# A change to a kernel

A Trainium2 kernel in Tile. Each change is traced through the code before it is run; then its result is given, and at the end why.

## The inputs

From the reference program:

~~~python
D_MODEL = 1024
BATCH = 1
SEQ = 1024
DEPTH = 2
HEAD_DIM = 64
NORM_EPS = 1e-6
A_HEADS = 8
A_WIDTH = A_HEADS * HEAD_DIM
LORA_W = 64
LORA_A = 64
LNX_EPS = 64e-5
B_GROUPS = 8
B_GROUP_DIM = 64
B_WIDTH = B_GROUPS * B_GROUP_DIM
CHUNK = 128
GMLP_LN_EPS = 1e-5
EVEN_MIX = A_WIDTH + B_WIDTH
SHIFT_W = 3 * A_WIDTH + LORA_W + LORA_A
EVEN_IN = SHIFT_W + 2 * B_WIDTH + EVEN_MIX
C_HEADS = 16
C_KV_HEADS = 2
C_GROUP = C_HEADS // C_KV_HEADS
WINDOW = 128
ODD_MIX = C_HEADS * HEAD_DIM
KV_W = C_KV_HEADS * HEAD_DIM
ODD_IN = ODD_MIX + 2 * KV_W + ODD_MIX
N_EVEN = (DEPTH + 1) // 2
N_ODD = DEPTH // 2
kernel_name = "hybrid_rwkv7_gmlp_swa_adaln"
_drawn_inputs = setup_inputs
def setup_inputs(seed: int = 0) -> dict:
    key = jax.random.key(seed)
    ks = jax.random.split(key, 32)
    f32 = jnp.float32
    nrm = lambda k, shape, s: (jax.random.normal(k, shape, f32) * s).astype(f32)
    D = D_MODEL
    return {
        "x": nrm(ks[0], (BATCH, SEQ, D), 1.0),
        "c": nrm(ks[1], (BATCH, D), 1.0),
        "ada_w": nrm(ks[2], (DEPTH, D, 3 * D), 0.2 * D ** -0.5),
        "ada_b": nrm(ks[3], (DEPTH, 3 * D), 0.1),
        "norm_g": 1.0 + nrm(ks[4], (DEPTH, D), 0.02),
        "e_w_in": nrm(ks[5], (N_EVEN, D, EVEN_IN), D ** -0.5),
        "e_mu": jax.random.uniform(ks[6], (N_EVEN, SHIFT_W), f32),
        "e_w0": -0.5 + nrm(ks[7], (N_EVEN, A_WIDTH), 0.5),
        "e_w_up": nrm(ks[8], (N_EVEN, LORA_W, A_WIDTH), 0.5 * LORA_W ** -0.5),
        "e_a0": nrm(ks[9], (N_EVEN, A_WIDTH), 0.5),
        "e_a_up": nrm(ks[10], (N_EVEN, LORA_A, A_WIDTH), 0.5 * LORA_A ** -0.5),
        "e_k_k": 0.85 + nrm(ks[11], (N_EVEN, A_WIDTH), 0.05),
        "e_k_a": 1.0 + nrm(ks[12], (N_EVEN, A_WIDTH), 0.05),
        "e_r_k": nrm(ks[13], (N_EVEN, A_HEADS, HEAD_DIM), 0.1),
        "e_lnx_g": 1.0 + nrm(ks[14], (N_EVEN, A_WIDTH), 0.02),
        "e_lnx_b": nrm(ks[15], (N_EVEN, A_WIDTH), 0.02),
        "e_sg_ln_g": 1.0 + nrm(ks[16], (N_EVEN, B_WIDTH), 0.02),
        "e_sg_ln_b": nrm(ks[17], (N_EVEN, B_WIDTH), 0.02),
        "e_sg_w": nrm(ks[18], (N_EVEN, B_GROUPS, CHUNK, CHUNK), CHUNK ** -0.5),
        "e_sg_b": 1.0 + nrm(ks[19], (N_EVEN, B_GROUPS, CHUNK), 0.02),
        "e_w_out": nrm(ks[20], (N_EVEN, EVEN_MIX, D), EVEN_MIX ** -0.5),
        "o_w_in": nrm(ks[21], (N_ODD, D, ODD_IN), D ** -0.5),
        "o_sinks": nrm(ks[22], (N_ODD, C_HEADS), 0.5),
        "o_w_out": nrm(ks[23], (N_ODD, ODD_MIX, D), ODD_MIX ** -0.5),
        "final_g": 1.0 + nrm(ks[24], (D,), 0.02),
    }
def setup_inputs(seed=0):
    import zlib
    import numpy as np
    out = dict(_drawn_inputs(seed))
    spreads = {}
    factors = {'norm_g': 8.0,
     'e_w0': 28.672,
     'e_w_up': 64.0,
     'e_a0': 3.509,
     'e_a_up': 3.916,
     'e_k_k': 64.0,
     'e_k_a': 8.0,
     'e_r_k': 3.348,
     'e_lnx_g': 64.0,
     'e_lnx_b': 181.674,
     'e_sg_ln_g': 64.0,
     'e_sg_ln_b': 64.0,
     'e_sg_b': 64.0,
     'o_sinks': 200.0,
     'final_g': 22.121,
     'e_sg_w': 3.733,
     'o_w_in': 8.0,
     'o_w_out': 8.0}
    for name, (base, spread) in spreads.items():
        noise = np.random.default_rng([zlib.crc32(name.encode()), seed]).standard_normal(out[name].shape)
        drawn = base * np.exp(spread * noise) if base else spread * noise
        out[name] = __import__('jax').numpy.asarray(drawn.astype(out[name].dtype))
    for name, factor in factors.items():
        out[name] = (out[name] * factor).astype(out[name].dtype)
    return out
~~~

## The kernel

This version passes the check below. Parts that the changes do not touch are left out, as marked.

~~~python
import math
from contextlib import ExitStack
import numpy as np
import concourse.bacc as _bacc
import concourse.bass as bass
import concourse.tile as tile
from concourse import mybir
from concourse._compat import with_exitstack
F32 = mybir.dt.float32
F32R = mybir.dt.float32r
BF16 = mybir.dt.bfloat16
AF = mybir.ActivationFunctionType
# ... lines 13 to 16 left out
P = 128
# ... lines 18 to 39 left out
for _name, _w in (
    ("ident", 128), ("cblk", 128), ("oblk", 128), ("sel", 2), ("mr", 64), ("ma", 64),
    ("lt16", 128), ("m01", 2), ("bm", 2), ("tri", 128), ("alibi", 256),
# ... lines 43 to 49 left out
LAT = {"debt": 0.7, "share": 0.4, "p1": 2.31, "uw": 3.0, "mq": 4.0, "f0": 0.5, "sv0": 4.0, "wo": 2.31, "x1": 6.0, "yf": 7.85, "fetch": 3.85, "unit_norm": 12.0, "c81": 4.0, "qt1": 1.5, "bkt": 1.0, "qt2": 20.0, "qt3": 1.65, "qt4": 1.77, "qt5": 1.2, "qt6": 1.0, "yn": 12.0, "gm_tail1": 1.0, "gm_tail2": 12.0, "lnb": 1.0, "do_ada1": 5.25, "pick1": 0.5, "hop": 1.3, "ada": 8.0}
def _consts():
    c = np.zeros((P, NCON), np.float32)
    def put(name, a):
        c[:, CONSTS[name]:CONSTS[name] + a.shape[1]] = a
# ... lines 55 to 69 left out
    put("m01", np.stack([lane == 0, lane == 1], 1))
# ... lines 71 to 79 left out
def tile_kernel(ctx, tc, x, cons, par, rows, ada, ada0, ew, wup, sgw, sgb, ewo, ow, owo, out, dbg=None):
# ... lines 81 to 90 left out
    def cost(lhsT, rhs):
        n = math.prod(rhs.shape[1:])
        m = math.prod(lhsT.shape[1:])
# ... lines 94 to 99 left out
    def transpose(out, in_, ident):
        clock[0] += 512 / 2400.0
        return nc.tensor.transpose(out, in_, ident)
    V = nc.vector
# ... lines 104 to 106 left out
    wp = ctx.enter_context(tc.tile_pool(name="wp", bufs=2))
# ... lines 108 to 110 left out
    ps = pes.enter_context(tc.tile_pool(name="ps", bufs=2, space=PSUM, reuse_waits="tile"))
# ... lines 112 to 114 left out
        return ps.tile([P, HT], F32, name=name, tag="m", bufs=2)
    def pg(name):
        return ps.tile([P, HT], F32, name=name, tag="g", bufs=1)
    def psc(name):
        return ps.tile([P, HT], F32, name=name, tag="sc", bufs=1)
    def pM():
        return ps.tile([P, HT], F32, name="pM", tag="M", bufs=1)
# ... lines 122 to 137 left out
    V.tensor_scalar(out=ommu, in0=prm[:, COLS["mu"]:COLS["mu"] + 13], scalar1=-1.0, scalar2=1.0, op0=ALU.mult, op1=ALU.add)
    w0h = der[:, 13:17]
    V.tensor_scalar(out=w0h, in0=prm[:, COLS["w0"]:COLS["w0"] + 4], scalar1=0.5, scalar2=None, op0=ALU.mult)
    a0h = der[:, 17:21]
    V.tensor_scalar(out=a0h, in0=prm[:, COLS["a0"]:COLS["a0"] + 4], scalar1=0.5, scalar2=None, op0=ALU.mult)
    kah = der[:, 21:25]
    V.tensor_scalar(out=kah, in0=prm[:, COLS["ka"]:COLS["ka"] + 4], scalar1=0.5, scalar2=None, op0=ALU.mult)
    omka = der[:, 25:29]
    V.tensor_scalar(out=omka, in0=kah, scalar1=-1.0, scalar2=1.0, op0=ALU.mult, op1=ALU.add)
    rkh = der[:, 29:33]
    V.tensor_scalar(out=rkh, in0=prm[:, COLS["rk"]:COLS["rk"] + 4], scalar1=0.5, scalar2=None, op0=ALU.mult)
    lgh = der[:, 33:37]
    V.tensor_scalar(out=lgh, in0=prm[:, COLS["lg"]:COLS["lg"] + 4], scalar1=0.5, scalar2=None, op0=ALU.mult)
    lbh = der[:, 37:41]
    V.tensor_scalar(out=lbh, in0=prm[:, COLS["lb"]:COLS["lb"] + 4], scalar1=0.5, scalar2=None, op0=ALU.mult)
# ... lines 153 to 155 left out
    V.scalar_tensor_tensor(out=cth, in0=cth, scalar=1.0, in1=prm[:, 0:8], op0=ALU.add, op1=ALU.mult)
    V.tensor_scalar(out=cond, in0=cth, scalar1=0.5, scalar2=None, op0=ALU.mult)
# ... lines 158 to 166 left out
        V.tensor_tensor(out=dst, in0=pt[:, 0:nn], in1=prm[:, base:base + nn], op=ALU.add)
# ... lines 168 to 174 left out
        V.tensor_tensor(out=st[:, 2:3], in0=st[:, 0:1], in1=st[:, 1:2], op=ALU.add)
        V.tensor_scalar(out=st[:, 2:3], in0=st[:, 2:3], scalar1=1.0 / D, scalar2=NORM_EPS, op0=ALU.mult, op1=ALU.add)
        G.tensor_tensor(out=st[:, 3:4], in0=st[:, 2:3], in1=nhalf[:, 0:1], op=ALU.pow)
        return st[:, 3:4]
    def h_block(layer, xn, h, c0, pool, pf, bufs, tag):
        hi, lo = h[c0 // HT]
        sl = slice(c0 % HT, c0 % HT + P)
        for g in range(2):
            gs = slice(g * 4, g * 4 + 4)
# ... lines 184 to 194 left out
        raws = [wp.tile([P, 4, P], F32, name="wraw", tag="wraw", bufs=3) for g in range(2)]
# ... lines 196 to 200 left out
    def wsplit(raws, pace=True, E=G):
        hi = wp.tile([P, KC, P], F32R, name="whi", tag="whi", bufs=2)
        lo = wp.tile([P, KC, P], F32R, name="wlo", tag="wlo", bufs=2)
        for g in range(2):
            gs = slice(g * 4, g * 4 + 4)
# ... lines 206 to 241 left out
    BOOST = 1000000
# ... lines 243 to 253 left out
        V.scalar_tensor_tensor(out=dst[:, 1:HT], in0=pt[:, 0:HT - 1], scalar=PC("mu", n), in1=dst[:, 1:HT], op0=ALU.mult, op1=ALU.add)
# ... lines 255 to 259 left out
    def lora_evac(half, pt):
        sl = slice(half * HT, (half + 1) * HT)
# ... lines 262 to 275 left out
    with tc.tile_pool(name="st0", bufs=1, side="right", reuse_waits="tile") as sp, tc.manual_schedule(engines={nc.tensor.engine}):
# ... lines 277 to 295 left out
        def wpiece(i, g):
            gs = slice(g * 4, g * 4 + 4)
# ... lines 298 to 301 left out
        def ada_first(q):
# ... lines 303 to 317 left out
            ks2 = slice(2 * q, 2 * q + 2)
# ... lines 319 to 341 left out
        pts = [pproj("p0"), pproj("p1"), pM(), ps.tile([P, HT], F32, name="py", tag="y", bufs=1)]
# ... lines 343 to 392 left out
    gl = gls.enter_context(tc.tile_pool(name="gl", bufs=1, reuse_waits="tile"))
    res = ExitStack()
    u0 = res.enter_context(tc.tile_pool(name="u0", bufs=1, side="right", reuse_waits="tile"))
    rsol = res.enter_context(tc.tile_pool(name="rsol", bufs=1, side="right", reuse_waits="tile"))
    rcon = rsol.tile([P, NC1 - NC0], F32, name="rcon")
# ... lines 398 to 400 left out
    Z = rsol.tile([P, 8, P], F32, name="Z")
# ... lines 402 to 405 left out
    rows2 = (slice(0, 64), slice(64, 128))
    def utile(u, shape, name):
        return (u1 if u % 2 else u0).tile(shape, F32, name=name, tag=name, bufs=1)
    def tmp(nm, tag="t", bufs=5):
        return (lp if tag == "tp" else rt).tile([P, HT], F32, name=nm, tag=tag, bufs=bufs)
    def norm_scale(pt, sq, scale, eps, op0, op1, nm, pool):
        S.activation(sq, pt, AF.Square)
        st = pool.tile([P, 8], F32, name="ns" + nm, tag="ns" + nm, bufs=2)
        V.tensor_reduce(out=st, in_=sq.rearrange("p (a b) -> p a b", b=64), axis=AX.X, op=ALU.add)
        V.tensor_scalar(out=st, in0=st, scalar1=scale, scalar2=eps, op0=op0, op1=op1)
        iv = pool.tile([P, 8], F32, name="ni" + nm, tag="ni" + nm, bufs=2)
        G.tensor_tensor(out=iv, in0=st, in1=nhalf[:, 0:8], op=ALU.pow)
        V.tensor_tensor(out=sq.rearrange("p (a b) -> p a b", b=64), in0=pt.rearrange("p (a b) -> p a b", b=64), in1=iv.unsqueeze(2).to_broadcast([P, 8, 64]), op=ALU.mult)
    def front(un):
        j, half = un // 2, un % 2
        kS, rS, vS = ks.pop(un)
        ls = slice(half * HT, (half + 1) * HT)
        cj = slice(j * P, (j + 1) * P)
# ... lines 424 to 427 left out
        pw = pM()
# ... lines 429 to 440 left out
        V.tensor_tensor(out=f, in0=kS, in1=f, op=ALU.mult)
# ... lines 442 to 447 left out
            transpose(pt[:, b * P:(b + 1) * P], kkn[:, b * P:(b + 1) * P], ident)
        sq = tmp("sqk")
        norm_scale(pt, sq, 1e-24, None, ALU.max, ALU.bypass, "k", rt)
        yield LAT["unit_norm"]
        pb = pm("kb")
        for b in range(4):
            transpose(pb[:, b * P:(b + 1) * P], sq[:, b * P:(b + 1) * P], ident)
        S.activation(kkn, pb, AF.Copy)
        kk8 = c8(kkn)
        f8 = c8(f)
        e28 = c8(E2)
        BK = rsol.tile([P, 8, P], F32, name="BK", tag="BK", bufs=1)
        V.tensor_tensor(out=BK[0:64, :, 64:128], in0=f8[0:64], in1=e28[0:64], op=ALU.mult)
        V.tensor_tensor(out=BK[64:128, :, 0:64], in0=f8[64:128], in1=e28[64:128], op=ALU.mult)
        V.scalar_tensor_tensor(out=tha, in0=tha, scalar=1.0, in1=E2, op0=ALU.add, op1=ALU.mult)
        aE8 = c8(tha)
        V.scalar_tensor_tensor(out=BK[0:64, :, 0:64], in0=kk8[0:64], scalar=0.5, in1=aE8[0:64], op0=ALU.mult, op1=ALU.mult)
        V.scalar_tensor_tensor(out=BK[64:128, :, 64:128], in0=kk8[64:128], scalar=0.5, in1=aE8[64:128], op0=ALU.mult, op1=ALU.mult)
        qb = tmp("qb")
        S.activation(qb, rS, AF.Copy, scale=rkh[:, j:j + 1])
        G.tensor_tensor(out=qb, in0=qb, in1=f, op=ALU.mult)
        qh = [rt.tile([P, HT], F32R, name="qh", tag="t", bufs=5) for n in range(2)]
        S.activation(qh[0], qb, AF.Copy)
        G.tensor_tensor(out=qh[1], in0=qb, in1=qh[0].bitcast(F32), op=ALU.subtract)
        pre[0] = un + 1
        yield lambda: scanned[0] >= un - 1
        AR = utile(un, [P, 2, 8, 64], "AR")
        e18 = c8(E1)
        V.scalar_tensor_tensor(out=AR[:, 0, :, 1:64], in0=kk8[:, :, 1:64], scalar=-1.0, in1=e18[:, :, 0:63], op0=ALU.mult, op1=ALU.mult)
        V.tensor_scalar(out=AR[:, 0, :, 0:1], in0=kk8[:, :, 0:1], scalar1=-1.0, scalar2=None, op0=ALU.mult)
        G.tensor_tensor(out=AR[:, 1, :, :], in0=c8(rS), in1=e18, op=ALU.mult)
        dC = lp.tile([P, 8], F32, name="dC", tag="dC", bufs=3)
        G.tensor_copy(dC.unsqueeze(2), e18[:, :, 63:64])
        us[un] = dict(AR=AR, BK=BK, dC=dC)
        solvable[0] = un + 1
        yield LAT["f0"]
        SV = utile(un, [P, 8, 2, 64], "SV")
        pv = pm("vn")
        for q in range(4):
            mm(pv[:, q * P:(q + 1) * P], lhsT=vS[:, q * P:(q + 1) * P], rhs=cblk, start=True, stop=True)
        pv4 = pv.rearrange("p (q e v) -> p q e v", q=4, e=2)
        S.activation(SV[64:128, 0:8:2, 0, :], pv4[0:64, :, 0, :], AF.Copy)
        S.activation(SV[64:128, 1:8:2, 0, :], pv4[64:128, :, 0, :], AF.Copy)
        S.activation(SV[0:64, 0:8:2, 1, :], pv4[0:64, :, 1, :], AF.Copy)
        S.activation(SV[0:64, 1:8:2, 1, :], pv4[64:128, :, 1, :], AF.Copy)
        yield LAT["c81"]
        BR = utile(un, [P, 8, 2, 2, 64], "BR")
        for g in range(2):
            pt = pm("bkt")
            for i in range(4):
                transpose(pt[:, i * P:(i + 1) * P], BK[:, g * 4 + i, :], ident)
            yield LAT["bkt"]
            S.activation(BR[:, g * 4:g * 4 + 4, :, 0, :], pt.rearrange("p (c e k) -> p c e k", c=4, e=2), AF.Copy)
        PA = utile(un, [P, 8, 2, 64], "PA")
        pt = pm("an")
        for i in range(4):
            transpose(pt[:, i * P:(i + 1) * P], AR[:, 0, 2 * i:2 * i + 2, :], ident)
        p4 = pt.rearrange("p (i e k) -> p i e k", i=4, e=2)
        for e in range(2):
            for cp in range(2):
                S.activation(PA[rows2[e], cp:8:2, 1, :], p4[rows2[cp], :, e, :], AF.Copy)
        us[un].update(SV=SV, BR=BR, PA=PA)
        scannable[0] = un + 1
        pq = pm("bon")
        for n in range(2):
            mm(pq, lhsT=oblr, rhs=qh[n], start=n == 0, stop=n == 1)
        yield lambda: posted[0] >= un - 1
        bv = lp.tile([P, HT], F32, name="bv", tag="bv", bufs=2)
        V.tensor_tensor(out=bv, in0=pq, in1=vS, op=ALU.mult)
        us[un].update(bv=bv)
    def solve(un):
        AR, BK = us[un]["AR"], us[un].pop("BK")
        yield LAT["sv0"]
# ... lines 521 to 531 stand in the diff
            cg = slice(g * 4, g * 4 + 4)
            pts = [pm("A"), pM()]
            for i in range(4):
                c = g * 4 + i
                for hd in range(2):
                    hs = rows2[hd]
                    mm(pts[hd][:, i * P:(i + 1) * P], lhsT=BK[hs, c, :], rhs=AR[hs, :, c, :], start=True, stop=True)
            for hd in range(2):
                os = rows2[1 - hd]
                p4 = pts[hd].rearrange("p (c t) -> p c t", t=P)
                V.tensor_tensor(out=BR[:, cg, hd, 1, :], in0=p4[:, :, 64:128], in1=mr4, op=ALU.mult)
                V.tensor_tensor(out=AV[os, cg, :], in0=p4[os, :, 0:64], in1=ma4[os], op=ALU.mult)
                b0 = hd * 64
                for qd in range(2):
                    rows = slice(b0 + qd * 32, b0 + qd * 32 + 32)
                    ac = qd * 32
                    S.activation(Dgv[rows, cg, :, :], p4[rows, :, ac:ac + 32].rearrange("p c (b t) -> p c b t", b=2), AF.Copy)
# ... lines 549 to 562 stand in the diff
            nc_ = i // 2 + 1
# ... lines 564 to 575 stand in the diff
        pt = pm("p1")
        for c in range(8):
            for e in range(2):
                mm(pt[rows2[e], c * 64:c * 64 + 64], lhsT=AV[rows2[1 - e], c, :], rhs=SV[rows2[1 - e], c, e, :], start=True, stop=True, tile_position=(64 - e * 64, e * 64))
# ... lines 580 to 599 stand in the diff
            G.memset(Z[e * 64 + 32:e * 64 + 64, :, e * 64:e * 64 + 32], 0.0)
        for qd in range(4):
            rs = slice(qd * 32, qd * 32 + 32)
            zc = qd * 32
            if qd % 2:
                V.tensor_copy(Z[rs, :, zc:zc + 32], Zq[rs])
            else:
                S.activation(Z[rs, :, zc:zc + 32], Zq[rs], AF.Copy)
        yield LAT["qt4"]
        p1 = pM()
        p1v = p1.rearrange("p (c t) -> p c t", t=64)
        for c in range(8):
# ... lines 612 to 621 stand in the diff
                mm(p1v[a:a + 32, c, 32:64], lhsT=M1[b:b + 32, c, :], rhs=Zq[b:b + 32, c, :], start=True, stop=True, tile_position=(b, a))
        S.activation(Z[0:32, :, 32:64], p1v[0:32, :, 32:64], AF.Copy)
        S.activation(Z[64:96, :, 96:128], p1v[64:96, :, 32:64], AF.Copy)
        yield LAT["qt6"]
    def prep(un):
        u = us[un]
        AR, SV, BR, PA, dC = (u[k] for k in ("AR", "SV", "BR", "PA", "dC"))
        for g in range(2):
            cg = slice(g * 4, g * 4 + 4)
            pt = pm("uw")
            for i in range(4):
                mm(pt[:, i * P:(i + 1) * P], lhsT=Z[:, g * 4 + i, :], rhs=PA[:, g * 4 + i, :, :], start=True, stop=True)
            p4 = pt.rearrange("p (c a v) -> p c a v", c=4, a=2)
            S.activation(PA[:, cg, 1, :], p4[:, :, 1, :], AF.Copy)
            S.activation(SV[0:64, cg, 0, :], p4[0:64, :, 0, :], AF.Copy)
            S.activation(SV[64:128, cg, 1, :], p4[64:128, :, 0, :], AF.Copy)
        wdone[0] = un + 1
        yield LAT["uw"]
        for g in range(2):
            cg = slice(g * 4, g * 4 + 4)
            pt = pm("mq")
            for i in range(4):
                for e, hs in enumerate(rows2):
                    mm(pt[hs, i * P:(i + 1) * P], lhsT=PA[hs, g * 4 + i, 1, :], rhs=BR[hs, g * 4 + i, e, :, :], start=True, stop=True)
            p4 = pt.rearrange("p (c a v) -> p c a v", c=4, a=2)
            for e, hs in enumerate(rows2):
                V.tensor_tensor(out=Z[hs, cg, hs], in0=p4[hs, :, 0, :], in1=i2[hs].unsqueeze(1).to_broadcast([64, 4, 64]), op=ALU.add)
            V.tensor_tensor(out=AR[:, 1, cg, :], in0=p4[:, :, 1, :], in1=AR[:, 1, cg, :], op=ALU.add)
        pn = pm("pn")
        for c in range(8):
            for e, hs in enumerate(rows2):
                mm(pn[hs, c * 64:c * 64 + 64], lhsT=BR[:, c, e, 0, :], rhs=SV[:, c, e, :], start=True, stop=True)
        V.tensor_tensor(out=PA[:, :, 0, :], in0=pn.rearrange("p (c v) -> p c v", c=8), in1=dC.unsqueeze(2).to_broadcast([P, 8, 64]), op=ALU.mult)
        yield LAT["mq"]
    def scan(un):
        half, u = un % 2, us[un]
        AR, SV, BR, PA, dC = (u[k] for k in ("AR", "SV", "BR", "PA", "dC"))
        if half:
            V.tensor_copy(PA[:, 0, 1, :], Sst)
        else:
            V.tensor_copy(PA[:, 1, 1, :], PA[:, 0, 0, :])
        yield LAT["hop"]
        pc = psc("chain")
        for c in range(1 - half, 8 - half):
            yc = slice(c * 64, c * 64 + 64)
            mm(pc[:, yc], lhsT=Z[:, c, :], rhs=PA[:, c, 1, :], start=True, stop=True)
            if c == 7 - half:
                hopped[0] = un + 1
            V.scalar_tensor_tensor(out=PA[:, c + 1, 1, :] if c < 7 else Sst, in0=pc[:, yc], scalar=dC[:, c:c + 1], in1=PA[:, c, 0, :], op0=ALU.mult, op1=ALU.add)
            if c == 4:
                py = ps.tile([P, HT], F32, name="py", tag="y", bufs=1)
                for i in range(8):
                    for e, hs in enumerate(rows2):
                        mm(py[hs, i * 64:i * 64 + 64], lhsT=BR[:, i, e, 1, :], rhs=SV[:, i, e, :], start=i == 0, stop=False)
            if c < 7:
                yield LAT["hop"]
        for c in range(1 - half, 8):
            for hs in rows2:
                mm(py[hs, c * 64:c * 64 + 64], lhsT=AR[hs, 1, c, :], rhs=PA[hs, c, 1, :], start=False, stop=c == 7)
        return py
    def post(un, py):
        j, bv = un // 2, us[un]["bv"]
        sq = tmp("sqy", "tp", 2)
        norm_scale(py, sq, 1.0 / 64, LNX_EPS, ALU.mult, ALU.add, "y", lp)
        yield LAT["yn"]
        pb = pm("yt")
        for b in range(4):
            transpose(pb[:, b * P:(b + 1) * P], sq[:, b * P:(b + 1) * P], ident)
        yc = tmp("yc", "tp", 2)
        y4 = yc.rearrange("p (b c t) -> p b c t", b=4, c=2)
        p4 = pb.rearrange("p (b e t) -> p b e t", b=4, e=2)
        for e in range(2):
            for cp in range(2):
                S.activation(y4[rows2[e], :, cp, :], p4[rows2[cp], :, e, :], AF.Copy)
        V.scalar_tensor_tensor(out=bv, in0=yc, scalar=lgh[:, j:j + 1], in1=bv, op0=ALU.mult, op1=ALU.add)
    def silu2(pt, th):
        S.activation(th, pt, AF.Tanh, scale=0.5)
        V.scalar_tensor_tensor(out=th, in0=th, scalar=1.0, in1=pt, op0=ALU.add, op1=ALU.mult)
    tri = gl.tile([P, P], F32, name="tri")
    nc.scalar.dma_start(out=tri, in_=cons[:, NC1:NC2])
    def ghalf(nm, tag, bufs):
        return gl.tile([P, HT], F32, name=nm, tag=tag, bufs=bufs)
    def gm_consts(j):
        sgwt = gl.tile([P, 2, P], F32, name="sgwt", tag="sgwt", bufs=1)
        nc.scalar.dma_start(out=sgwt, in_=sgw[:, 2 * j:2 * j + 2, :])
        lnb = gl.tile([P, P], F32, name="lnb", tag="lnb", bufs=1)
        nc.scalar.dma_start(out=lnb, in_=rows[3, j * P:(j + 1) * P].partition_broadcast(P))
        bst = gl.tile([P, P], F32, name="bst", tag="bst", bufs=1)
        for g in range(2):
            nc.scalar.dma_start(out=bst[g * 64:g * 64 + 64, :], in_=sgb[2 * j + g, :].partition_broadcast(64))
        return sgwt, lnb, bst
    def gm_tail(j, half, vT):
        sgwt, lnb, bst = gmc[j]
        yield LAT["gm_tail1"]
        if half == 0:
            paced(G.tensor_tensor(out=sgwt, in0=sgwt, in1=tri.unsqueeze(1).to_broadcast([P, 2, P]), op=ALU.mult))
        vn = gl.tile([P, 4, 2, 64], F32, name="vn", tag="vn", bufs=1)
        pv = pg("gvn")
        for i in range(4):
            mm(pv[:, i * P:(i + 1) * P], lhsT=vT[:, i * P:(i + 1) * P], rhs=cblk, start=True, stop=True)
        sq = ghalf("gsq", "gt", 3)
        S.activation(sq, pv, AF.Square)
        st = gl.tile([P, 8], F32, name="gst", tag="gst", bufs=2)
        V.tensor_reduce(out=st, in_=sq.rearrange("p (a d) -> p a d", d=64), axis=AX.X, op=ALU.add)
        V.tensor_scalar(out=st, in0=st, scalar1=1.0 / 64, scalar2=GMLP_EPS, op0=ALU.mult, op1=ALU.add)
        rs = gl.tile([P, 8], F32, name="grs", tag="grs", bufs=2)
        G.tensor_tensor(out=rs, in0=st, in1=nhalf[:, 0:8], op=ALU.pow)
        vg = vn.rearrange("p b g d -> p (b g) d")
        V.tensor_tensor(out=vg, in0=pv.rearrange("p (a d) -> p a d", d=64), in1=rs.unsqueeze(2).to_broadcast([P, 8, 64]), op=ALU.mult)
        yield LAT["gm_tail2"]
        yield lambda: (j, half) in gated_u
        if half == 0:
            pb = pg("lnb")
            for g in range(2):
                mm(pb[g * 64:g * 64 + 64, 0:P], lhsT=lnb[:, g * 64:g * 64 + 64], rhs=sgwt[:, g, :], start=True, stop=True)
            V.tensor_tensor(out=bst, in0=pb[:, 0:P], in1=bst, op=ALU.add)
            yield LAT["lnb"]
        ut = gated_u.pop((j, half))
        px = pg("mix")
        for i in range(4):
            for g in range(2):
                mm(px[g * 64:g * 64 + 64, i * P:(i + 1) * P], lhsT=vn[:, i, g, :], rhs=sgwt[:, g, :], start=True, stop=True)
        mx = ghalf("mx", "gt", 3)
        V.scalar_tensor_tensor(out=mx.rearrange("p (b t) -> p b t", t=P), in0=px.rearrange("p (b t) -> p b t", t=P), scalar=PC("sg", j), in1=bst.unsqueeze(1).to_broadcast([P, 4, P]), op0=ALU.mult, op1=ALU.add)
        V.tensor_tensor(out=ut, in0=mx, in1=ut, op=ALU.mult)
        nc.sync.dma_start(out=y0d[:, 4 + j, half * HT:(half + 1) * HT], in_=ut)
    def do_ada(layer, part):
        for n in range(2):
            acc = ghalf("adacc", "gt", 3)
            c0 = part * D + n * HT
            for k in range(KC):
                raw = gl.tile([P, HT], F32, name="araw", tag="araw", bufs=1)
                nc.sync.dma_start(out=raw, in_=ada[layer, k * P:(k + 1) * P, c0:c0 + HT])
                yield LAT["do_ada1"]
                if k:
                    op = V.scalar_tensor_tensor(out=acc, in0=raw, scalar=cond[:, k:k + 1], in1=acc, op0=ALU.mult, op1=ALU.add)
                else:
                    op = V.tensor_scalar(out=acc, in0=raw, scalar1=cond[:, 0:1], scalar2=None, op0=ALU.mult)
                paced(op)
            yield LAT["ada"]
            if part < 2:
                ada_cols(layer, acc, part, n * 4, 4, pg)
            else:
                pt = pg("adag")
                mm(pt[0:1, :], lhsT=ones[:, 0:1], rhs=acc, start=True, stop=True)
                S.activation(acc[0:1, :], pt[0:1, :], AF.Copy)
# ... lines 768 to 774 stand in the diff
            silu2(pt, gz)
            gzs[2 * j + half] = gz
        return f
    def u_evac(j):
        def f(half, pt):
            uts[j, half] = ghalf("uT", "uT", 2)
            S.activation(uts[j, half], pt, AF.Copy, scale=0.5)
        return f
    def zg_evac(j):
        def f(half, pt):
            gz = ghalf("ggz", "gt", 3)
            silu2(pt, gz)
            ut = uts.pop((j, half))
            G.tensor_tensor(out=ut, in0=gz, in1=ut, op=ALU.mult)
            gated_u[j, half] = ut
        return f
    tailq = []
    def v_evac(j):
        def f(half, pt):
            vT = ghalf("vT", "gt", 3)
            S.activation(vT, pt, AF.Copy)
            tailq.append(gm_tail(j, half, vT))
        return f
    jobs = []
    for j in range(4):
        def zok(j=j):
            return posted[0] >= 2 * j and fronts[0] >= min(j + 1, ZF)
        jobs.append((21 + j, z_evac(j), zok))
    for j in range(4):
        def ok(j=j):
            return fronts[0] >= 2 * j - 1
        for n in (4 + j, j, 8 + j) if j else ():
            jobs.append((n, krv_evac(n, j), ok))
    for j in range(4):
        def gok(j=j):
            return tails[0] >= 2 * j and fronts[0] >= min(j + 1, 3)
        for n, e in ((17 + j, v_evac(j)), (13 + j, u_evac(j)), (25 + j, zg_evac(j))):
            jobs.append((n, e, gok))
    def stream():
        def pick():
            for i, job in enumerate(jobs):
                if job[2]():
                    jobs.pop(i)
                    if 17 <= job[0] < 21:
                        gmc[job[0] - 17] = gm_consts(job[0] - 17)
                    return job[1], wfetch(ew[job[0]]), job[0]
            return None
        for i in range(4):
            if i == 1:
                cur = pick()
            pt = yield from gproj(ws[i], 1)
            FIRST[i][1](1, pt)
            if i == 1:
                w = wsplit(cur[1])
        while cur:
            nxt = pick()
            pt = yield from gproj(w, 0)
            cur[0](0, pt)
            if nxt:
                wn = wsplit(nxt[1])
            pt = yield from gproj(w, 1)
            if cur[2] < 12:
                yield lambda: (solvable, pre, fronts)[cur[2] // 4][0] >= 2 * (cur[2] % 4)
            cur[0](1, pt)
            while jobs and nxt is None:
                nxt = pick()
                if nxt is None:
                    yield LAT["pick1"]
                else:
                    yield LAT["fetch"]
                    wn = wsplit(nxt[1])
            cur = nxt
            if cur:
                w = wn
        done["h1"] = new_h()
    def prioritised(gen, offset):
        val = None
        while True:
            with tc.high_priority(offset=offset):
                try:
                    val = next(gen)
                except StopIteration:
                    return
            yield val
    def fronts_thread():
        for un in range(8):
            yield lambda: len(ks.get(un, ())) == 3 and solving[0] >= un
            yield from prioritised(front(un), BOOST)
            fronts[0] = un + 1
    def solve_thread():
# ... lines 865 to 870 stand in the diff
        scanned[0] = un + 1
        threads.append([1, post_gen(un, py), clock[0], None])
    def post_gen(un, py):
        yield from prioritised(post(un, py), BOOST)
        yield lambda: un in gzs
        j, half = un // 2, un % 2
        gz = gzs.pop(un)
        V.scalar_tensor_tensor(out=gz, in0=us.pop(un)["bv"], scalar=lbh[:, j:j + 1], in1=gz, op0=ALU.add, op1=ALU.mult)
        nc.sync.dma_start(out=y0d[:, j, half * HT:(half + 1) * HT], in_=gz)
        posted[0] = un + 1
    def prep_thread():
        for un in range(8):
            yield lambda: solved[0] > un
            yield from prioritised(prep(un), BOOST)
            prepped[0] = un + 1
    def scan_thread():
        for un in range(8):
            yield lambda: prepped[0] > un
            yield from prioritised(scan_gen(un), 2 * BOOST)
    def tail_thread():
        while tails[0] < 8:
            yield lambda: bool(tailq)
            yield from tailq.pop(0)
            tails[0] += 1
    def ada_thread():
        yield lambda: fronts[0] >= 1
        for layer, part in ((1, 0), (1, 1), (0, 2), (1, 2)):
            yield from do_ada(layer, part)
        done["ada"] = True
    x1d = dp.tile([T, D], F32, name="x1d")
    done = {}
    stored = [0]
    def wo0_thread():
        wo = done["wo0"] = []
        pool = None
        def alloc(i):
            if i < 6:
                return [rt.tile([P, HT], F32R, name="wo", tag="krv" if i < 3 else "t", bufs=6 if i < 3 else 5) for n in range(2)] if i < 5 else \
                    [rt.tile([P, HT], F32R, name="wo", tag=t, bufs=b) for t, b in (("t", 5), ("wupt", 1))]
            if i == 6:
                t = rt.tile([P, 2, HT], F32R, name="wo", tag="lora")
                return [t[:, 0, :], t[:, 1, :]]
            return [pool.tile([P, HT], F32R, name="wo", tag="wo", bufs=18) for n in range(2)]
        yield lambda: fronts[0] == 8
        for i in range(16):
            if i == 7:
                yield lambda: hopped[0] == 8
                res.close()
                pool = wes.enter_context(tc.tile_pool(name="woB", bufs=1, side="right", reuse_waits="tile"))
            raw = wp.tile([P, HT], F32, name="woraw", tag="wraw", bufs=3)
            nc.sync.dma_start(out=raw, in_=ewo[i // 2 * P:(i // 2 + 1) * P, i % 2 * HT:(i % 2 + 1) * HT])
            yield LAT["wo"]
            hi, lo = alloc(i)
            wo.append((hi, lo))
            a = S.activation(hi, raw, AF.Copy)
            b = (V if i % 2 else G).tensor_tensor(out=lo, in0=raw, in1=hi.bitcast(F32), op=ALU.subtract)
            paced(a, b)
        done["wo"] = True
    def x1_tail(b, x1):
        for n in range(2):
            nc.sync.dma_start(out=x1d[b * P:(b + 1) * P, n * HT:(n + 1) * HT], in_=x1[n])
        r = rms_scale(x1, gl, pg)
        for n in range(2):
            V.tensor_scalar(out=x1[n], in0=x1[n], scalar1=r, scalar2=None, op0=ALU.mult)
        yield LAT["x1"]
        h_block(1, x1, done["h1"], b * P, gl, pm, 3, "gt")
        stored[0] += 1
    def out0_thread():
        yield lambda: "h1" in done and "wo" in done and "ada" in done and posted[0] >= 7 and tails[0] >= 7
        gate = []
        for n in range(2):
            ns = slice(n * HT, (n + 1) * HT)
            g, b = gl.tile([P, HT], F32, name="gate", tag="uT", bufs=2), gl.tile([P, HT], F32, name="gateb", tag="gt", bufs=3)
            nc.scalar.dma_start(out=g, in_=gated[0, ns].partition_broadcast(P))
            nc.scalar.dma_start(out=b, in_=rows[0, ns].partition_broadcast(P))
            V.tensor_tensor(out=g, in0=g, in1=b, op=ALU.add)
            gate.append(g)
        wo = done["wo0"]
        def fetch(b):
            raws = [wp.tile([P, 4, P], F32, name="wraw", tag="wraw", bufs=3) for g in range(2)]
            for g in range(2):
                nc.sync.dma_start(out=raws[g], in_=y0d[:, g * 4:g * 4 + 4, b * P:(b + 1) * P])
            return raws
        nxt = fetch(0)
        yield LAT["yf"]
        for b in range(NB):
            if nxt is None:
                yield lambda: posted[0] == 8 and tails[0] == 8
                nxt = fetch(b)
                yield LAT["yf"]
            yh, yl = wsplit(nxt, True, V)
            nxt = None
            if b + 1 < NB and (b + 1 < 4 or posted[0] == 8 and tails[0] == 8):
                nxt = fetch(b + 1)
            yield lambda: stored[0] >= b - 1
            xt = [lp.tile([P, HT], F32, name="xr", tag=t, bufs=2) for t in ("bv", "gz")]
            for n in range(2):
                nc.scalar.dma_start(out=xt[n], in_=x[b * P:(b + 1) * P, n * HT:(n + 1) * HT])
            for n in range(2):
                ns = slice(n * HT, (n + 1) * HT)
                pt = pproj("op")
                for k in range(KC):
                    for m, (u, w) in enumerate(((yh, 0), (yh, 1), (yl, 0))):
                        mm(pt, lhsT=u[:, k, :], rhs=wo[2 * k + n][w], start=(k == 0 and m == 0), stop=(k == KC - 1 and m == 2))
                        yield 0.0
                V.tensor_tensor(out=pt, in0=pt, in1=gate[n], op=ALU.mult)
                V.tensor_tensor(out=xt[n], in0=pt, in1=xt[n], op=ALU.add)
            threads.append([3, x1_tail(b, xt), clock[0], None])
            if b == NB - 2:
                raws = wfetch(ow[8])
        done["w8"] = wsplit(raws)
        raws = wfetch(ow[9])
        yield lambda: stored[0] >= 4
        done["k0"] = yield from gproj(done["w8"], 0, done["h1"])
# ... lines 985 to 991 stand in the diff
        while threads:
            threads.sort(key=lambda t: t[0])
            live = []
            for t in threads:
                if t[3] is not None and t[3]():
                    t[3], t[2] = None, clock[0]
                if t[3] is None:
                    live.append(t)
            assert live, "no thread can go on"
            ready = [t for t in live if t[2] <= clock[0] + 1e-9]
            go = next((t for t in ready if t[0] >= 6), None) if debt > LAT["debt"] else None
            go = go or (ready[0] if ready else None)
            if go is None:
                go = min(live, key=lambda t: t[2])
                debt = max(0.0, debt - (go[2] - clock[0]))
                clock[0] = go[2]
            t0 = clock[0]
            try:
                v = next(go[1])
            except StopIteration:
                threads.remove(go)
                continue
            debt = max(0.0, debt + (clock[0] - t0) * (LAT["share"] if go[0] < 6 else -1.0))
            if callable(v):
                go[3] = v
            else:
                go[2] = clock[0] + v
    with tc.manual_schedule(engines={nc.tensor.engine}):
        drive()
    wes.close()
    rfs.close()
    gls.close()
    les.close()
    pes.close()
    if "x1" in dbg:
        nc.sync.dma_start(out=dbg["x1"], in_=x1d)
    h = done["h1"]
    ps = ctx.enter_context(tc.tile_pool(name="ps1", bufs=2, space=PSUM, reuse_waits="tile"))
    def p1(tag):
        return ps.tile([P, HT], F32, name="p" + tag, tag=tag, bufs=2)
    ypl = ctx.enter_context(tc.tile_pool(name="ypl", bufs=1, side="right", reuse_waits="tile"))
    y = ypl.tile([P, KC, T], F32, name="y1")
    at = ctx.enter_context(tc.tile_pool(name="at", bufs=1, side="right", reuse_waits="tile"))
    nsink = at.tile([P, 16], F32, name="nsink")
    nc.scalar.dma_start(out=nsink, in_=rows[4, 0:16].partition_broadcast(P))
    V.tensor_scalar(out=nsink, in0=nsink, scalar1=-1.0, scalar2=None, op0=ALU.mult)
    alibi = at.tile([P, 2 * P], F32, name="alibi")
    nc.scalar.dma_start(out=alibi, in_=cons[:, NC2:NCON])
    KH = [at.tile([P, T], F32R, name=f"KH{g}") for g in range(2)]
    KL = [at.tile([P, T], F32R, name=f"KL{g}") for g in range(2)]
    for half in range(2):
        sl = slice(half * HT, (half + 1) * HT)
        pt = proj(done["w8"], h, half) if half else done["k0"]
        for g in range(2):
            a = slice(g * 64, g * 64 + 64)
            o = slice(64 - g * 64, 128 - g * 64)
            S.activation(KH[g][a, sl], pt[a, :], AF.Copy)
            V.tensor_tensor(out=KL[g][a, sl], in0=pt[a, :], in1=KH[g][a, sl].bitcast(F32), op=ALU.subtract)
            V.tensor_copy(KH[g][o, sl], KH[g][a, sl].bitcast(F32))
            V.tensor_copy(KL[g][o, sl], KL[g][a, sl].bitcast(F32))
    VV = at.tile([P, NB, 2, 2, 64], F32R, name="VV")
    for half in range(2):
        vt = at.tile([P, HT], F32, name="vt", tag="zth", bufs=2)
        S.activation(vt, proj(done["w9"], h, half) if half else done["v0"], AF.Copy)
        pt = p1("T")
        for i in range(4):
            transpose(pt[:, i * P:(i + 1) * P], vt[:, i * P:(i + 1) * P], ident)
        p5 = pt.rearrange("p (b g d) -> p b g d", b=4, g=2)
        vb = slice(half * 4, half * 4 + 4)
        for g in range(2):
            S.activation(VV[:, vb, g, 0, :], p5[:, :, g, :], AF.Copy)
            V.tensor_tensor(out=VV[:, vb, g, 1, :], in0=p5[:, :, g, :], in1=VV[:, vb, g, 0, :].bitcast(F32), op=ALU.subtract)
    N1 = 4
    def attend(n, half, Q, bias):
        g = n // 4
        for i2 in range(2):
            po = ps.tile([P, 2, 2, P], F32, name="po", tag="O", bufs=2)
            for i1 in range(2):
# ... lines 1070 to 1074 left out
                pS3 = p1("S").rearrange("p (e k) -> p e k", e=2)
                Sx = at.tile([P, 2, 2 * P + 2], F32, name="Sx", tag="Sx", bufs=5)
                nm = at.tile([P, 2], F32, name="nm", tag="nm", bufs=4)
                sm = at.tile([P, 2], F32, name="sm", tag="sm", bufs=4)
                G.tensor_copy(Sx[:, :, 2 * P:2 * P + 1], nsink[:, 2 * n:2 * n + 2].unsqueeze(2))
# ... lines 1080 to 1082 left out
                for e in range(2):
                    hd = 2 * n + e
                    V.tensor_tensor_reduce(out=Sx[:, e, off:2 * P], in0=pS3[:, e, 0:nk], in1=bias[e][:, off:], scale=1.0,
                                           scalar=nsink[:, hd:hd + 1], op0=ALU.add, op1=ALU.min, accum_out=nm[:, e:e + 1])
                pr = Sx
                for e in range(2):
                    S.activation(pr[:, e, off:2 * P + 1], Sx[:, e, off:2 * P + 1], AF.Exp, bias=nm[:, e:e + 1], scale=-1.0, accum_out=sm[:, e:e + 1])
# ... lines 1090 to 1094 left out
                pT = p1("T")
# ... lines 1096 to 1102 left out
                ks = slice(2 - nkb, 2)
# ... lines 1104 to 1111 left out
            ysl = slice(half * HT + i2 * 2 * P, half * HT + (i2 + 1) * 2 * P)
# ... lines 1113 to 1119 left out
    def zgate(n, w, half):
        sl = slice(half * HT, (half + 1) * HT)
# ... lines 1122 to 1124 left out
        V.scalar_tensor_tensor(out=y[:, n, sl], in0=th, scalar=1.0, in1=pt, op0=ALU.add, op1=ALU.mult)
    def qproj(n, w, half):
        pt = proj(w, h, half)
        Q = []
        for e in range(2):
            a = slice(e * 64, e * 64 + 64)
            o = slice(64 - e * 64, 128 - e * 64)
# ... lines 1132 to 1157 left out
    for n in range(KC):
        bias = biases(n)
        for half in range(2 if n < N1 else 1):
            with tc.high_priority(offset=BOOST):
# ... lines 1162 to 1168 left out
            raw = wp.tile([P, HT], F32, name="wraw", tag="wraw", bufs=3)
# ... lines 1170 to 1173 left out
    for n in range(N1, KC):
        with tc.high_priority(offset=BOOST):
# ... lines 1176 to 1179 left out
    def half_tiles(name, tag, bufs, src, dt=F32):
        ts = [at.tile([P, HT], dt, name=name, tag=tag, bufs=bufs) for n in range(2)]
        for n in range(2):
            nc.scalar.dma_start(out=ts[n], in_=src(slice(n * HT, (n + 1) * HT)))
# ... lines 1184 to 1187 left out
        V.tensor_tensor(out=gate[n], in0=gate[n], in1=gb[n], op=ALU.add)
    fg = half_tiles("fg", "zth", 2, lambda ns: rows[2, ns].partition_broadcast(P))
    for b in range(NB):
        sl = slice(b * P, (b + 1) * P)
# ... lines 1192 to 1194 left out
        V.tensor_tensor(out=yl, in0=y[:, :, sl], in1=yh.bitcast(F32), op=ALU.subtract)
# ... lines 1196 to 1213 left out
        V.tensor_scalar(out=st[:, 0:1], in0=st[:, 0:1], scalar1=1.0 / D, scalar2=NORM_EPS, op0=ALU.mult, op1=ALU.add)
# ... lines 1215 to 1225 left out
def _layout(i):
# ... lines 1227 to 1238 left out
    def tiles(w):
        n = w.shape[1] // P
# ... lines 1241 to 1256 left out
def kernel(**inputs):
    from concourse.bass_utils import run_bass_kernel_spmd as _run
    arrays = _layout(inputs)
    nc = _bacc.Bacc("TRN2", target_bir_lowering=False, num_devices=1)
    args = {
        k: nc.dram_tensor(k, a.shape, mybir.dt.from_np(a.dtype), kind="ExternalInput").ap()
# ... lines 1263 to 1269 left out
~~~

## The check

Each version is built for the chip and then run in the instruction-level simulator with its race detector on. The run must end, and the outputs must be finite and agree with the reference within bounds. A version can fail by a data race, a semaphore race, a deadlock, NaN or inf, wrong values, a read of memory that it has not written, or a refusal by the build. The simulator fills memory that was never written with NaN and refuses most reads of bytes that still belong to an earlier tile. Tile gives a tile its slot at its first write; tiles of one tag take their slots in the order in which the code first writes them, while other ready work may be reordered; a deadlock over slots is found when the kernel is built.

## Change 1, to the kernel above

~~~diff
--- before.py
+++ after.py
@@ -521,11 +521,11 @@
         yield lambda: scannable[0] > un
         SV, BR, PA = (us[un][k] for k in ("SV", "BR", "PA"))
         AV = rsol.tile([P, 8, 64], F32, name="AV", tag="AV", bufs=1)
-        def qt(nm, shape=(16, 16)):
-            return rsol.tile([P, *shape], F32, name=nm, tag="q", bufs=5)
-        Dg = qt("Dg")
+        def qt(nm, tag, shape=(16, 16), bufs=1):
+            return rsol.tile([P, *shape], F32, name=nm, tag=tag, bufs=bufs)
+        Dg = qt("Dg", "Dg")
         Dgv = Dg.rearrange("p (b c) t -> p c b t", b=2)
-        N21 = rsol.tile([P, 8, 32], F32, name="N21", tag="N21", bufs=1)
+        N21 = rsol.tile([P, 8, 32], F32, name="N21", tag="N21", bufs=2)
         mr4 = RC("mr", 64).unsqueeze(1).to_broadcast([P, 4, 64])
         ma4 = RC("ma", 64).unsqueeze(1).to_broadcast([P, 4, 64])
         for g in range(2):
@@ -549,14 +549,15 @@
                 S.activation(N21[b0:b0 + 32, cg, :], p4[b0:b0 + 32, :, 32:64], AF.Copy)
             yield LAT["qt1"]
         solving[0] = un + 1
-        LN = rsol.tile([P, 16, 32], F32, name="LN", tag="LN", bufs=1)
-        V.transpose(LN, Dg.rearrange("p x t -> p t x").unsqueeze(2).to_broadcast([P, 16, 2, 16]))
         LT = rsol.tile([P, 16, 8], F32, name="LT", tag="LT", bufs=1)
         S.activation(LT.rearrange("p a b -> p (a b)"), RC("lt16", 128), AF.Copy)
         m01 = RC("m01", 2)
-        Lf = qt("Lf")
-        V.tensor_scalar(out=Lf, in0=LN[:, :, 0:16], scalar1=m01[:, 0:1], scalar2=None, op0=ALU.mult)
-        V.scalar_tensor_tensor(out=Lf, in0=LN[:, :, 16:32], scalar=m01[:, 1:2], in1=Lf, op0=ALU.mult, op1=ALU.add)
+        Lf = qt("Lf", "Lf")
+        for x in (slice(0, 8), slice(8, 16)):
+            LN = qt("LN", "LN", (8, 32))
+            V.transpose(LN, Dg[:, :, x].rearrange("p x t -> p t x").unsqueeze(2).to_broadcast([P, 8, 2, 16]))
+            V.tensor_scalar(out=Lf[:, x, :], in0=LN[:, :, 0:16], scalar1=m01[:, 0:1], scalar2=None, op0=ALU.mult)
+            V.scalar_tensor_tensor(out=Lf[:, x, :], in0=LN[:, :, 16:32], scalar=m01[:, 1:2], in1=Lf[:, x, :], op0=ALU.mult, op1=ALU.add)
         V.memset(Lf.rearrange("p a b -> p (a b)")[:, 0:256:17], 1.0)
         LTt = LT.rearrange("p i c -> p c i")
         for i in range(1, 16):
@@ -564,12 +565,12 @@
             pr = rsol.tile([P, 8, 16], F32, name="pr", tag="pr", bufs=1)
             V.tensor_tensor(out=pr[:, 0:nc_, 0:i + 1], in0=Lf[:, i:i + 1, 0:i + 1].to_broadcast([P, nc_, i + 1]), in1=LTt[:, 0:nc_, 0:i + 1], op=ALU.mult)
             V.tensor_reduce(out=LT[:, i, 0:nc_], in_=pr[:, 0:nc_, 0:i + 1], axis=AX.X, op=ALU.add)
-        Tm = qt("Tm")
+        Tm = qt("Tm", "LN")
         V.transpose(Tm.rearrange("p x (k r) -> p k r x", r=2), LTt.unsqueeze(2).to_broadcast([P, 8, 2, 16]))
-        ZT = qt("ZT", (8, 32))
+        ZT = qt("ZT", "Z3", (8, 32), 3)
         V.tensor_tensor(out=ZT.rearrange("p c (b t) -> p b c t", b=2), in0=Tm.rearrange("p (b c) t -> p b c t", b=2),
                         in1=RC("bm", 2).unsqueeze(2).unsqueeze(3).to_broadcast([P, 2, 8, 16]), op=ALU.mult)
-        Zq = qt("Zq", (8, 32))
+        Zq = qt("Zq", "Z3", (8, 32), 3)
         V.transpose(Zq, ZT)
         Df = Dg.rearrange("p x t -> p (x t)")
         yield LAT["p1"]
@@ -580,20 +581,25 @@
         S.activation(PA[:, :, 0, :], pt.rearrange("p (c v) -> p c v", c=8), AF.Copy)
         yield LAT["qt2"]
         p1 = pM()
-        p2 = p1[:, 256:384].rearrange("p (c t) -> p c t", t=16)
         for c in range(8):
             for qd in range(4):
                 a = qd * 32
                 mm(p1[a:a + 32, c * 32:c * 32 + 32], lhsT=Df[a:a + 16, 112 + c * 16:144 + c * 16], rhs=ZT[a:a + 16, c, :], start=True, stop=True, tile_position=(a, a))
-        M0 = qt("M0", (8, 32))
+        M0 = qt("M0", "Z3", (8, 32), 3)
         S.activation(M0, p1[:, 0:256].rearrange("p (c t) -> p c t", t=32), AF.Copy)
+        us[un].update(N21=N21, Zq=Zq, M0=M0)
+    def invert(un):
+        N21, Zq, M0 = (us[un].pop(k) for k in ("N21", "Zq", "M0"))
+        def qt(nm, tag, shape=(16, 16), bufs=1):
+            return rsol.tile([P, *shape], F32, name=nm, tag=tag, bufs=bufs)
         yield LAT["qt3"]
+        p2 = pM()[:, 0:128].rearrange("p (c t) -> p c t", t=16)
         for c in range(8):
             for qd in range(4):
                 a = qd * 32
                 mm(p2[a:a + 32, c, :], lhsT=M0[a:a + 32, c, :], rhs=Zq[a:a + 32, c, 16:32], start=True, stop=True, tile_position=(a, a))
         V.tensor_tensor(out=Zq[:, :, 16:32], in0=Zq[:, :, 16:32], in1=p2, op=ALU.add)
-        Tq = qt("Tq", (8, 32))
+        Tq = qt("Tq", "Z3", (8, 32), 3)
         V.transpose(Tq, Zq)
         yield lambda: hopped[0] >= un
         for e in range(2):
@@ -612,10 +618,11 @@
             for hd in range(2):
                 a, b = hd * 64, hd * 64 + 32
                 mm(p1v[b:b + 32, c, 0:32], lhsT=N21[a:a + 32, c, :], rhs=Tq[a:a + 32, c, :], start=True, stop=True, tile_position=(a, b))
-        M1 = qt("M1", (8, 32))
+        M1 = N21
         S.activation(M1[32:64], p1v[32:64, :, 0:32], AF.Copy)
         S.activation(M1[96:128], p1v[96:128, :, 0:32], AF.Copy)
         yield LAT["qt5"]
+        p1v = pM().rearrange("p (c t) -> p c t", t=64)
         for c in range(8):
             for hd in range(2):
                 a, b = hd * 64, hd * 64 + 32
@@ -768,7 +775,7 @@
                 nc.sync.dma_start(out=gated[layer:layer + 1, n * HT:(n + 1) * HT], in_=acc[0:1, :])
     us, gzs, uts, gated_u, gmc = {}, {}, {}, {}, {}
     solving, solved, fronts, posted, tails, scanned = [0], [0], [0], [0], [0], [0]
-    solvable, pre, scannable, wdone, hopped, prepped = [0], [0], [0], [0], [0], [0]
+    halved, solvable, pre, scannable, wdone, hopped, prepped = [0], [0], [0], [0], [0], [0], [0]
     def z_evac(j):
         def f(half, pt):
             gz = lp.tile([P, HT], F32, name="gz", tag="gz", bufs=2)
@@ -865,6 +872,11 @@
         for un in range(8):
             yield lambda: solvable[0] > un
             yield from prioritised(solve(un), BOOST)
+            halved[0] = un + 1
+    def invert_thread():
+        for un in range(8):
+            yield lambda: halved[0] > un
+            yield from prioritised(invert(un), BOOST)
             solved[0] = un + 1
     def scan_gen(un):
         py = yield from scan(un)
@@ -985,7 +997,7 @@
         done["w9"] = wsplit(raws)
         done["v0"] = yield from gproj(done["w9"], 0, done["h1"])
     wes = ExitStack()
-    threads = [[0, scan_thread(), 0.0, None], [1, prep_thread(), 0.0, None], [1, solve_thread(), 0.0, None], [2, fronts_thread(), 0.0, None],
+    threads = [[0, scan_thread(), 0.0, None], [1, prep_thread(), 0.0, None], [1, invert_thread(), 0.0, None], [1, solve_thread(), 0.0, None], [2, fronts_thread(), 0.0, None],
                [4, tail_thread(), 0.0, None], [5, ada_thread(), 0.0, None], [6, stream(), 0.0, None], [5, wo0_thread(), 0.0, None], [7, out0_thread(), 0.0, None]]
     def drive():
         clock[0] = debt = 0.0
~~~

### Trace

1. Diff in order.
 - Hunk 1: `qt` now takes a tag. `Dg` moves from tag "q" (5 slots) to its own tag with 1 slot. `N21` goes from 1 to 2 slots.
 - Hunk 2: `LN` shrinks from [P,16,32] to two [P,8,32] tiles on tag "LN" (1 slot). `Lf` gets its own tag and is filled in halves of its middle index.
 - Hunk 3: `Tm` takes tag "LN". `ZT` and `Zq` take tag "Z3" (3 slots).
 - Hunk 4: `M0` and `Tq` also take "Z3". `solve` ends after `M0`, and a generator `invert` takes over. `p2` gets a fresh `pM()` (tag "M", one bank).
 - Hunk 5: `M1 = N21`. A fresh `pM()` serves the last product.
 - Hunks 6 to 8: counter `halved`, `invert_thread`, and its place before `solve_thread`.

2. Space in `rsol`, per partition. Before: "q" 5 x 1024, `LN` 2048, `N21` 1024, total 8192 bytes. After: `Dg` 1024, `Lf` 1024, "LN" 1024, "Z3" 3072, `N21` 2048, total 8192. The sum is unchanged.

3. Does the halved transpose give the same `Lf`? The old input, as `p t x` with a broadcast of 2, has one 32-column block per t: columns q = dup*16 + x. The Trainium skill states for VectorE that the transpose works on independent 32x32 blocks, so LN[q, t, r] = Dg[r, q%16, t] inside each quadrant. The new `Dg[:, :, x]` slices the last index, which is t: 0..7, then 8..15. The rearranged input is [P,8,2,16], eight whole blocks, and `Lf[:, x, :]` receives exactly those t. First trip t = 0..7, last trip t = 8..15; together they cover all 16 before the diagonal `V.memset`. Values are the same.

4. Does `for x in` damage the kernel argument `x`, which `out0_thread` reads as `x[b*P:...]`? The loop sits inside `solve`, so the name is local to that generator and nothing declares it otherwise. The outer `x` is untouched.

5. Tag "LN", one slot: LN(0..7), LN(8..15), `Tm`. Each predecessor's last reader is a VectorE op traced before the next first write (`scalar_tensor_tensor` for LN). `Tm` is last read by the `ZT` multiply, ahead of the next unit's LN. No later tile feeds an earlier reader, so no slot cycle. Tile supplies the waits between these ops.

6. `M1 = N21`: which rows? `N21[b0:b0 + 32, cg, :]` with b0 = 0, 64 writes rows 0..31 and 64..95. `M1[32:64]` and `M1[96:128]` write the other rows. The final product reads `M1[b:b+32]`, b = 32, 96, written just before it; the first product reads a = 0, 64. No overwritten or unwritten row is read.

7. PSUM. `p1` in `solve` is filled in columns 0..255 for all four quadrants, and `M0` copies those 256 columns. `p2` now starts its own tile: 8 x 16 = 128 columns, four quadrants, all read by the add. In the last pair, the first tile is written at rows b, columns 0..31 of each c, and read there by both M1 copies. The second is written at rows a, columns 32..63, and read at 0:32 and 64:96, columns 32..63. Every product has `start=True, stop=True`, so a cleared bit harms no open sum. Reuse of the one bank waits for the previous tile's readers, because the tiles are separate allocations. Operands and tile positions are those of the old code.

8. Can units overlap so that "Z3" or "M" deadlocks? TensorE order is manual, equal to trace order. The danger would be `p1` of solve(n+1) holding "M" while `M0` lacks a slot that only a later p2 product of invert(n) frees. When may solve(n+1) start? `solvable` for n+1 is set behind `scanned[0] >= un - 1` in front(n+1), so `scanned >= n`. For n >= 1 that implies scan(n-1) ended, invert(n-1) ended and `hopped >= n`. For n = 0 both gates are open at once.

9. Times from the late case, solve(n) ending at 0 with front(n+1) ready. invert(n): p2 and `Tq` at 1.65, the Z copies in the next step, first product at 3.42, last at 4.62, end at 5.62. solve(n+1): first A group at 4.0, second at 5.5, `ZT` and `Zq` at 7.0, `p1` products at about 9.3, `M0` after another 20. If a long PE step makes both ready together, the stable sort runs invert first. From such a jump at J, invert's last product comes at J+2.97 and `ZT` at J+3.0, which is close.

10. Suppose `ZT` does slip ahead of that last product. Live then are `Zq`(n) and perhaps `Tq`(n); `M0`(n) has had its last read, so `ZT` has a slot. `Zq`(n+1) waits for products that no intervening PE instruction blocks: the "p1" products use `AV` and `SV`, and the one using `ZT` comes over 20 later. `M0`(n+1) is later still. Even strict rotation (`ZT`(n+1) in `Zq`(n)'s slot) waits only on PE work traced ahead of the products that use `ZT`(n+1). The circle of step 8 does not close.

11. Middle trip n = 3: solve(3) has finished before invert(3) waits for `hopped >= 3`. p2 and `Tq`(3) are traced before that wait. solve(4) needs `scanned >= 3`, later than the hop. `Tq`(3) takes the slot of `ZT`(3), whose last reader is already traced. `N21`(4) has the second slot, and `N21`(5) needs `scanned >= 4`, after invert(3). Last trip n = 7: `hopped == 8` before `res.close()` comes only after invert(7), prep(7) and the last Z read of scan(7).

12. Moved waits and names. `solved` is now set by `invert_thread`, so prep(n) still follows the complete Z. Z writes still stand behind `hopped[0] >= un`. `N21`, `Zq` and `M0` enter `us[un]` before `halved` is raised, and `us.pop(un)` comes in `post_gen` afterwards. `AV`, `LT`, `Lf` and `Dg` are only used in `solve`, which runs serially. `SV`, `BR` and `PA` alternate by parity.

13. The left-out lines around `pw = pM()` may hold "M" over a yield; they are not printed. `front` already interleaved with this code before the split.

14. Weighing: no fault found. The riskiest new access is `M0`(n+1) needing a "Z3" slot while it holds the single "M" bank. It is closed by `yield lambda: scanned[0] >= un - 1` together with `yield LAT["qt2"]` and invert's place ahead of solve. The forecast is a pass.

Verdict before the run: it passes the check (chance of passing: 87 in 100).

### Result

The version passed the check.

## Why change 1 passed

A near version deadlocked:

~~~text
DeadlockException: Deadlock detected!
Tile sgwt_4399 (needed by I-4400, InstDMACopy from kernel.py::712) is waiting for a slot of tag 'sgwt' (without tag= or offset=, a tile's tag is its name) of pool 'gl' (bufs=1); all of that tag's slots are held by sgwt_1612.
Tile lnb_4401 (needed by I-4402, InstDMACopy from kernel.py::714) is waiting for a slot of tag 'lnb' (without tag= or offset=, a tile's tag is its name) of pool 'gl' (bufs=1); all of that tag's slots are held by lnb_1614.
[cut]
~~~

From that version to this one:

~~~diff
--- before.py
+++ after.py
@@ -623,4 +623,5 @@
         S.activation(M1[96:128], p1v[96:128, :, 0:32], AF.Copy)
         yield LAT["qt5"]
+        p1v = pM().rearrange("p (c t) -> p c t", t=64)
         for c in range(8):
             for hd in range(2):
~~~

Tag "M" has one slot (`bufs=1`), and TensorE runs in trace order under `manual_schedule`. The rule, from the code and from how Tile frees slots: a `pM()` tile must not have TensorE products still to come after a yield at which another thread may open its own.

The easiest place to break is the pair of products around `yield LAT["qt5"]` in `invert`. Since the split, `solve(un + 1)` can run there and executes `pts = [pm("A"), pM()]`. In this version the first tile's last readers, the two `M1` copies, are traced before that yield, and `p1v = pM().rearrange(...)` opens a fresh tile after it.

The near version lacks only that line. Its old tile was still to be written by the last products. A `pM()` tile opened in the gap would wait for those products, while its own matmuls stand ahead of them on TensorE, which closes a circle.

The message names `sgwt` and `lnb`, not "M". `gm_tail` matmuls read those tiles, so a blocked TensorE queue would leave their slots held: likely a consequence. The line that differs fixes the cause; the interleaved partner is likely `solve`.

On a chip. No chip run of this version is shown, and a pass in the simulator leaves that open.

The trace in hindsight. The forecast was right. Step 7 came nearest: it noted the fresh `pM()` and that bank reuse waits for the previous tile's readers, but did not ask what is traced during qt5. Step 9's own times, which leave out TensorE time, show it: `invert`'s products at 3.42 and 4.62, `solve`'s first A group at 4.0, between them. Step 14 ranked the `M0` slot as riskiest instead. The result settles the slot questions of steps 8 to 11 for the build. Step 13 rested on left-out lines around `pw = pM()`; the pass settles it for this schedule.

To carry over. When a generator is split so that two units interleave under a manual TensorE order, check for each single-slot PSUM tag that no tile is still to be written by TensorE after a yield where another thread can open a tile of that tag.
